# A change to a kernel

A Trainium2 kernel in Tile for eight cores. Each change is traced through the code before it is run; then its result is given, and at the end why.

## The inputs

From the reference program:

~~~python
D_MODEL = 1024
BATCH = 1
SEQ = 256
DEPTH = 1
CHUNK = 64
N_HEADS_A = 16
HEAD_A = D_MODEL // N_HEADS_A
WIDTH_A = N_HEADS_A * HEAD_A
D_DECAY_LORA = 64
D_AAA_LORA = 64
D_GATE_LORA = 160
GN_EPS = 64e-5
SPLITS_A = (WIDTH_A, WIDTH_A, WIDTH_A, D_DECAY_LORA, D_AAA_LORA, D_GATE_LORA)
COLS_A = sum(SPLITS_A)
GMLP_CHUNK = 2 * CHUNK
N_GROUPS_B = 8
GROUP_B = 128
WIDTH_B = N_GROUPS_B * GROUP_B
LN_EPS = 1e-5
N_BRANCHES = 2
IN_COLS = COLS_A + 2 * WIDTH_B + N_BRANCHES * D_MODEL
N_EXPERTS = 32
TOP_K = 4
D_FF_EXPERT = D_MODEL
SWIGLU_LIMIT = 7.0
SWIGLU_ALPHA = 1.702
MOE_BLOCK = 128
RMS_EPS = 1e-5
kernel_name = "hybrid_rwkv7_gmlp_gated_moe_block"
_drawn_inputs = setup_float32
def setup_float32(seed: int = 0) -> dict:
    key = jax.random.key(0)
    ks = jax.random.split(key, 32)
    L, D = DEPTH, D_MODEL
    f32 = jnp.float32
    def nrm(k, shape, scale):
        return jax.random.normal(k, shape, f32) * scale
    return {
        "x": jax.random.normal(ks[0], (BATCH, SEQ, D), f32),
        "norm1_g": 1.0 + nrm(ks[1], (L, D), 0.05),
        "w_in": nrm(ks[2], (L, D, IN_COLS), D ** -0.5),
        "b_gate": nrm(ks[3], (L, N_BRANCHES * D), 0.1),
        "time_mix": jax.random.uniform(ks[4], (L, COLS_A), f32),
        "w_decay_up": nrm(ks[5], (L, D_DECAY_LORA, WIDTH_A), D_DECAY_LORA ** -0.5),
        "w0": jax.random.uniform(ks[6], (L, WIDTH_A), f32, minval=-5.0, maxval=-1.0),
        "a_up": nrm(ks[7], (L, D_AAA_LORA, WIDTH_A), D_AAA_LORA ** -0.5),
        "a0": nrm(ks[8], (L, WIDTH_A), 0.1),
        "g_up": nrm(ks[9], (L, D_GATE_LORA, WIDTH_A), D_GATE_LORA ** -0.5),
        "k_k": 0.85 + nrm(ks[10], (L, WIDTH_A), 0.05),
        "k_a": 1.0 + nrm(ks[11], (L, WIDTH_A), 0.05),
        "r_k": nrm(ks[12], (L, WIDTH_A), 0.1),
        "gn_w": 1.0 + nrm(ks[13], (L, WIDTH_A), 0.05),
        "gn_b": nrm(ks[14], (L, WIDTH_A), 0.02),
        "ln_v_g": 1.0 + nrm(ks[15], (L, WIDTH_B), 0.05),
        "ln_v_b": nrm(ks[16], (L, WIDTH_B), 0.02),
        "w_spatial": nrm(ks[17], (L, N_GROUPS_B, GMLP_CHUNK, GMLP_CHUNK), GMLP_CHUNK ** -0.5),
        "b_spatial": 1.0 + nrm(ks[18], (L, N_GROUPS_B, GMLP_CHUNK), 0.1),
        "w_out": nrm(ks[19], (L, D, D), D ** -0.5),
        "norm2_g": 1.0 + nrm(ks[20], (L, D), 0.05),
        "w_router": nrm(ks[21], (L, D, N_EXPERTS), D ** -0.5),
        "b_router": nrm(ks[22], (L, N_EXPERTS), 0.01),
        "w_gate_up": nrm(ks[23], (L, N_EXPERTS, D, 2 * D_FF_EXPERT), D ** -0.5),
        "b_gate_up": nrm(ks[24], (L, N_EXPERTS, 2 * D_FF_EXPERT), 0.02),
        "w_down": nrm(ks[25], (L, N_EXPERTS, D_FF_EXPERT, D), D_FF_EXPERT ** -0.5),
        "b_down": nrm(ks[26], (L, N_EXPERTS, D), 0.02),
        "norm_f_g": 1.0 + nrm(ks[27], (D,), 0.05),
    }
def setup_float32(seed=0):
    import zlib
    import numpy as np
    out = dict(_drawn_inputs(seed))
    spreads = {}
    factors = {'a0': 2.706, 'gn_b': 3.046, 'ln_v_b': 4.28, 'b_gate_up': 5.598, 'b_down': 6.461}
    for name, (base, spread) in spreads.items():
        noise = np.random.default_rng([zlib.crc32(name.encode()), seed]).standard_normal(out[name].shape)
        drawn = base * np.exp(spread * noise) if base else spread * noise
        out[name] = __import__('jax').numpy.asarray(drawn.astype(out[name].dtype))
    for name, factor in factors.items():
        out[name] = (out[name] * factor).astype(out[name].dtype)
    return out
def setup_inputs():
    return {k: jnp.asarray(v).astype(jnp.bfloat16) for k, v in setup_float32(0).items()}
~~~

## The kernel

This version passes the check below. Parts that the changes do not touch are left out, as marked.

~~~python
import math
import concourse.bass as bass
from concourse import mybir
A8 = ("core_a", "core_b", "hbm")
GROUPS = [list(range(8))]
BF = mybir.dt.bfloat16
F32 = mybir.dt.float32
I32 = mybir.dt.int32
ALU = mybir.AluOpType
ACTF = mybir.ActivationFunctionType
CAP = 64
NEXP = 4
HC = 0.5 * math.exp(-0.5)
def input_shard_spec():
    last = (None, A8)
    return {
        "w_decay_up": (None, None, A8),
        "a_up": (None, None, A8),
        "g_up": (None, None, A8),
        "w0": last,
        "a0": last,
        "k_k": last,
        "k_a": last,
        "r_k": last,
        "gn_w": last,
        "gn_b": last,
        "ln_v_g": last,
        "ln_v_b": last,
        "w_spatial": (None, A8, None, None),
        "b_spatial": (None, A8, None),
# ... lines 31 to 36 left out
def kernel(tc, ins, outs):
    nc = tc.nc
    PE, DVE, ACT, POOL, SP = nc.tensor, nc.vector, nc.scalar, nc.gpsimd, nc.sync
    pid_sp = SP.partition_id()
    with (
        tc.sbuf_pool(name="const", bufs=1) as cp,
        tc.sbuf_pool(name="wts", bufs=18) as wp,
        tc.psum_pool(name="psum", bufs=8) as pp,
    ):
        def ps(dt=F32, tag="ps"):
            return pp.tile([128, 512 if dt == F32 else 1024], dt, name="ps", tag=tag)
        cur = [cp]
        def T(shape, dt, name):
            return cur[0].tile(shape, dt, name=name)
        def C(shape, dt, name):
            return cp.tile(shape, dt, name=name)
        stall = C([128, 8, 4], F32, "stall")
        ored8 = C([128, 8, 256], BF, "ored8")
        lred8 = C([32, 8, 32], F32, "lred8")
        h2a = C([128, 2048], BF, "h2a")
        gow = C([128, 2, 4], F32, "gow")
        cc_cm = tc.collective(replica_groups=GROUPS, shared_outs=[stall[:], ored8[:], lred8[:], h2a[:], gow[:]], sems=5)
        cc = cc_cm.__enter__()
        trig = {}
        def send(i, dst, src, **kw):
            inc = cc.remote_dma_broadcast_einops(dst, src, remote_sem=cc.sems[i], **kw)
            trig[i] = cc.last_trigger.ins
            cc.wait_inc(cc.sems[i], inc, acquire=[dst])
        s0_cm = tc.sbuf_pool(name="s0", bufs=1, side="right")
        s0p = s0_cm.__enter__()
        s1_cm = tc.sbuf_pool(name="s1", bufs=1)
        cur[0] = s1_cm.__enter__()
        def E(shape, dt, name):
            return s0p.tile(shape, dt, name=name)
        def W(nm, dt=F32):
            return cur[0].tile([128, 256], dt, name=nm, tag="w" if dt == F32 else "wb", bufs=18 if dt == F32 else 5)
        ld = SP.dma_start
        x = E([128, 2, 1024], BF, "x")
        for t in range(2):
            ld(out=x[:, t, :], in_=ins["x"][0, t * 128:(t + 1) * 128, :])
        hT = E([128, 8, 256], BF, "hT")
# ... lines 78 to 85 left out
        def load_win(nm):
            win[nm] = E([128, 8, 128], BF, "win_" + nm)
            ld(out=win[nm][:], in_=w_in[:, :, bass.ds(pid_sp * 128 + offs[nm], 128)])
        def load_vec(*nms):
            for nm in nms:
                i = ("w0", "a0", "k_k", "k_a", "r_k", "gn_w", "gn_b").index(nm)
                ld(out=prow[8 + i:9 + i, :], in_=ins[nm][0:1, :])
        wlo = E([128, 8, 288], BF, "wlo")
        ld(out=wlo[:], in_=w_in[:, :, 3072:3360])
        ld(out=prow[15:18, :], in_=ins["time_mix"][0, 0:3072].rearrange("(a c) -> a c", c=1024)[:, bass.ds(pid_sp * 128, 128)])
        ld(out=prow[18:20, :], in_=ins["time_mix"][0, 3072:3328].rearrange("(a c) -> a c", c=128))
        load_win("k")
        ld(out=prow[20:21, 0:32], in_=ins["time_mix"][0:1, 3328:3360])
        ld(out=prow[21:23, :], in_=ins["b_gate"][0, :].rearrange("(a c) -> a c", c=1024)[:, bass.ds(pid_sp * 128, 128)])
        load_vec("w0", "a0")
        load_win("r")
# ... lines 102 to 111 left out
        lnb = T([128, 128], BF, "lnb")
        ld(out=lng[:], in_=ins["ln_v_g"][0:1, :].broadcast_to([128, 128]))
        ld(out=lnb[:], in_=ins["ln_v_b"][0:1, :].broadcast_to([128, 128]))
        load_win("ga")
        gup = T([128, 2, 128], BF, "gup")
# ... lines 117 to 128 left out
        grow = T([4, 2, 256], BF, "grow")
        bgu = C([128, 2048], BF, "bgu")
        bdn = C([128, 1024], BF, "bdn")
        DVE.memset(bgu[:], 0.0)
        DVE.memset(bdn[:], 0.0)
        def late_loads():
            for t in range(2):
                for q in range(4):
                    g = t * 4 + q
                    ld(out=xg[g * 16:(g + 1) * 16, :], in_=ins["x"][0, bass.ds(pid_sp * 16 + t * 128, 16), q * 256:(q + 1) * 256])
            ld(out=wr[:], in_=ins["w_router"][0, :, :].rearrange("(k p) e -> p k e", p=128))
            ld(out=brt[:], in_=ins["b_router"][0:1, :])
            ld(out=grow[:, 0, :], in_=ins["norm2_g"][0, :].rearrange("(q f) -> q f", f=256))
            ld(out=grow[:, 1, :], in_=ins["norm_f_g"][:].rearrange("(q f) -> q f", f=256))
            ld(out=bgu[0:4, :], in_=ins["b_gate_up"][0, :, :])
            ld(out=bdn[0:4, :], in_=ins["b_down"][0, :, :])
        wgu, wdn = {}, {}
        hist = []
        def order(a, b):
            tc.add_manual_dep(a, b.name, mybir.DependencyInfo(mybir.DependencyClass.Sync, mybir.DependencyReason.DATA), reason="queue order")
        def wload(out, in_, depth=3, after=None):
            i = ld(out=out, in_=in_)
            if after is not None:
                order(i.ins, after)
            if len(hist) >= depth:
                tc.add_manual_dep(i.ins, hist[-depth].ins.name, mybir.DependencyInfo(mybir.DependencyClass.Sync, mybir.DependencyReason.DATA), reason="bounded queue")
            hist.append(i)
# ... lines 156 to 162 left out
        def load_chunk(pool, tag, i, depth=3, after=None):
            e, k = chunks[i]
            t_ = pool.tile([128, 2048], BF, name=tag, tag=tag)
            if k < 8:
                wload(t_[:], ins["w_gate_up"][0, e, k * 128:(k + 1) * 128, :], depth, after)
                wgu[e, k] = t_
            else:
                wload(t_[:].rearrange("p (a c) -> p a c", a=2), ins["w_down"][0, e, (k - 8) * 256:(k - 7) * 256, :].rearrange("(a p) c -> p a c", p=128), depth, after)
                wdn[e, k - 8] = t_
# ... lines 172 to 176 left out
        idb = C([128, 128], BF, "idb")
        idf = C([128, 128], F32, "idf")
# ... lines 179 to 196 left out
        POOL.affine_select(out=msk[:, 0:128], in_=msk[:, 0:128], compare_op=ALU.is_gt, fill=0.0, base=0, pattern=[[1, 128]], channel_multiplier=-1)
        POOL.affine_select(out=msk[:, 128:256], in_=msk[:, 128:256], compare_op=ALU.is_ge, fill=0.0, base=0, pattern=[[1, 128]], channel_multiplier=-1)
        mskl = T([128, 128], F32, "mskl")
        POOL.memset(mskl[:], 1.0)
        POOL.affine_select(out=mskl[:], in_=mskl[:], compare_op=ALU.is_gt, fill=0.0, base=0, pattern=[[-1, 128]], channel_multiplier=1)
        def newton_rsqrt(y, xin, t1, t2):
            DVE.tensor_scalar(y.bitcast(I32), xin.bitcast(I32), -0.5, float(0x5F3759DF), ALU.mult, ALU.add)
            for _ in range(2):
                DVE.scalar_tensor_tensor(t1, y, -0.5, y, ALU.mult, ALU.mult)
                DVE.tensor_mul(t2, t1, xin)
                DVE.scalar_tensor_tensor(y, t2, 1.5, y, ALU.add, ALU.mult)
        def rsq(out, in_, sc, bias, ops, n):
            DVE.tensor_scalar(out, in_, sc, bias, *ops)
            POOL.tensor_tensor(out, out, mhalf[:, 0:n], ALU.pow)
        po = T([128, 2048], BF, "po")
# ... lines 212 to 215 left out
        DVE.scalar_tensor_tensor(po[:, 1024:2048], x[:, 1, :], 1.0, x[:, 1, :], ALU.mult, ALU.mult, accum_out=ss1[:, 1:2])
        rsq(rs1[:], ss1[:], 1.0 / 1024, 1e-5, (ALU.mult, ALU.add), 2)
        g1c = T([128, 8], F32, "g1c")
        pt = ps(BF)
        PE.transpose(pt[:, 0:8], prow1[:], idb[0:8, 0:8])
        DVE.tensor_copy(g1c[:], pt[:, 0:8])
        pts = [ps(BF) for _ in range(4)]
        for k in range(8):
            for t in range(2):
                o = (k % 2) * 256 + t * 128
                PE.transpose(pts[k // 2][:, o:o + 128], x[:, t, k * 128:(k + 1) * 128], idb[:])
        for k in (0, 2, 4, 6, 1, 3, 5, 7):
            o = (k % 2) * 256
# ... lines 229 to 233 left out
        for t in range(2):
            DVE.tensor_scalar(dg[:, t, :], idf[:], rs1[:, t:t + 1], None, ALU.mult)
            PE.matmul(prs[:, t * 128:(t + 1) * 128], onesf[:, 0:128], dg[:, t, :], start=True, stop=True)
        ACT.copy(rsb[:], prs[:, 0:256])
        prm = T([128, 32], F32, "prm")
        prm2 = T([128, 16], F32, "prm2")
        P = lambda i: prm[:, i:i + 1]
        Q = lambda i: prm2[:, i:i + 1]
        pt = ps(BF)
        PE.transpose(pt[:, 0:32], prow[:], idb[0:32, 0:32])
        DVE.tensor_copy(prm[:], pt[:, 0:32])
        DVE.tensor_scalar(prm2[:, 0:2], prm[:, 8:10], 0.5, None, ALU.mult)
        DVE.tensor_scalar(prm2[:, 2:3], prm[:, 11:12], 0.5, None, ALU.mult)
        DVE.tensor_scalar(prm2[:, 3:4], prm[:, 11:12], -0.5, 1.0, ALU.mult, ALU.add)
        DVE.tensor_scalar(prm2[:, 4:10], prm[:, 15:21], -1.0, 1.0, ALU.mult, ALU.add)
        DVE.tensor_scalar(prm2[:, 10:12], prm[:, 21:23], 0.5, None, ALU.mult)
        sutr = C([128, 128], BF, "sutr")
# ... lines 251 to 257 left out
        qselb = T([4, 128], BF, "qselb")
        POOL.tensor_scalar(qselb[:], qsel[:], 0.0, None, ALU.is_equal)
        iot = C([128, CAP], F32, "iot")
        POOL.iota(iot[:], pattern=[[1, CAP]], base=0, channel_multiplier=0, allow_small_or_imprecise_dtypes=True)
        ohe = T([128, 4], F32, "ohe")
        POOL.memset(ohe[:], 0.0)
        POOL.affine_select(out=ohe[:], in_=ohe[:], compare_op=ALU.not_equal, fill=1.0, base=0, pattern=[[-1, 4]], channel_multiplier=1)
        oh1 = C([128, 4, CAP], BF, "oh1")
        POOL.tensor_copy(oh1[:], ohe[:].unsqueeze(2).broadcast_to([128, 4, CAP]))
        oh2 = C([128, 4, CAP], BF, "oh2")
        POOL.tensor_scalar(oh2[:], oh1[:], 2.0, None, ALU.mult)
        m16 = C([128, 128], F32, "m16")
        m32 = C([128, 2, 16], F32, "m32")
        def proj(dst, w, c0, cn, lo=True):
            n = 16 if lo else 8
            for i in range(n):
                PE.matmul(dst, w[:, i % 8, c0:c0 + cn], (hT, hL)[i // 8][:, i % 8, :], start=(i == 0), stop=(i == n - 1))
        def mixed(nm, w, c0, cn, pcol, lo=True):
            z = ps()
            proj(z[0:cn, 0:256], w, c0, cn, lo)
            zs = s0p.tile([128, 256], F32, name="zs", tag="zs", bufs=3)
            m = T([128, 256], F32, "zm_" + nm)
            DVE.tensor_mul(zs[0:cn, :], z[0:cn, 0:256], rsb[0:cn, :])
            ACT.activation(m[0:cn, :], zs[0:cn, :], ACTF.Copy, scale=Q(4 + pcol - 15)[0:cn, :])
            DVE.scalar_tensor_tensor(m[0:cn, 1:256], zs[0:cn, 0:255], P(pcol)[0:cn, :], m[0:cn, 1:256], ALU.mult, ALU.add)
            return m
        zl0 = mixed("l0", wlo, 0, 128, 18, False)
        zk = mixed("k", win["k"], 0, 128, 16)
        l0 = E([128, 256], BF, "l0")
        ACT.activation(l0[0:64, :], zl0[0:64, :], ACTF.Tanh)
        ACT.copy(l0[64:128, :], zl0[64:128, :])
        zr = mixed("r", win["r"], 0, 128, 15)
        kkr = T([128, 256], F32, "kkr")
# ... lines 291 to 300 left out
        thw = T([128, 256], F32, "thw")
        ACT.activation(thw[:], pw[:, 0:256], ACTF.Tanh, bias=Q(0), scale=0.5)
        tha = T([128, 256], F32, "tha")
        ACT.activation(tha[:], pa[:, 0:256], ACTF.Tanh, bias=Q(1), scale=0.5)
        rn = T([128, 256], F32, "rn")
        ssk = T([128, 256], F32, "ssk")
        nw1, nw2 = T([128, 256], F32, "nw1"), T([128, 256], F32, "nw2")
        DVE.tensor_scalar(ssk[:], pss[:, 0:256], 1e-24, None, ALU.max)
        newton_rsqrt(rn[:], ssk[:], nw1[:], nw2[:])
        zl1 = mixed("l1", wlo, 128, 128, 19, False)
        zl2 = mixed("l2", wlo, 256, 32, 20, False)
        cum = T([128, 257], F32, "cum")
        DVE.memset(cum[:, 0:1], 0.0)
        DVE.tensor_tensor_scan(cum[:, 1:257], ones256[:], thw[:], 0.0, ALU.add, ALU.add)
        mids = T([128, 4], F32, "mids")
        for c in range(2):
            DVE.tensor_scalar(mids[:, c:c + 1], cum[:, 128 * c + 64:128 * c + 65], HC, None, ALU.mult)
            DVE.tensor_scalar(mids[:, 2 + c:3 + c], cum[:, 128 * c + 64:128 * c + 65], -HC, None, ALU.mult)
        fac = T([128, 256], F32, "fac")
        POOL.tensor_scalar(fac[:], tha[:], Q(2), Q(3), ALU.mult, ALU.add)
        k2 = T([128, 256], F32, "k2")
        POOL.tensor_mul(k2[:], zk[:], fac[:])
        pvc = ps()
        PE.matmul(pvc[:, 0:256], cenf[:], zv[:], start=True, stop=True)
        vb = T([128, 256], BF, "vb")
        ACT.copy(vb[:], pvc[:, 0:256])
        def scaled(nm, lo=True):
            z = ps()
            proj(z[:, 0:256], win[nm], 0, 128, lo)
            zs = s0p.tile([128, 256], F32, name="zs", tag="zs", bufs=3)
            DVE.tensor_mul(zs[:], z[:, 0:256], rsb[:])
            return zs
        gth = {}
        def aside_g(i):
            nm = ("ga", "gb")[i]
            zs = scaled(nm, False)
            gth[nm] = T([128, 256], F32, "gth_" + nm)
            ACT.activation(gth[nm][:], zs[:], ACTF.Tanh, bias=Q(10 + i), scale=0.5)
        Pp, Pc, Pi = T([128, 256], F32, "Pp"), T([128, 256], F32, "Pc"), T([128, 256], F32, "Pi")
        for c in range(2):
            s = slice(c * 128, c * 128 + 128)
            s1 = slice(c * 128 + 1, c * 128 + 129)
            ACT.activation(Pi[:, s], cum[:, s1], ACTF.Exp, bias=mids[:, 2 + c:3 + c], scale=HC)
            ACT.activation(Pp[:, s], cum[:, s], ACTF.Exp, bias=mids[:, c:c + 1], scale=-HC)
# ... lines 345 to 402 left out
        TT, PL, PU = {}, {}, {}
# ... lines 404 to 407 left out
        def aside_ak():
            for h, c in HCs:
                hs = slice(64 * h, 64 * h + 64)
                cs = slice(c * 128, c * 128 + 128)
                pm2 = ps()
                PE.matmul(pm2[:, 0:256], kt[hs, cs], ar[hs, c, :, :].rearrange("p a t -> p (a t)"), start=True, stop=True)
                AK[h, c] = T([128, 256], BF, f"AK{h}{c}")
                DVE.tensor_mul(AK[h, c][:], pm2[:, 0:256], msk[:])
# ... lines 416 to 420 left out
        def aside_ln():
            DVE.tensor_reduce(sts[:], stall[:].rearrange("p r f -> p f r"), axis=mybir.AxisListType.X, op=ALU.add)
            DVE.tensor_scalar(mv[:, 0:4], sts[:], 1.0 / 1024, None, ALU.mult)
            DVE.tensor_mul(msq[:], mv[:, 0:2], mv[:, 0:2])
            DVE.tensor_sub(msq[:], mv[:, 2:4], msq[:])
            rsq(mv[:, 4:6], msq[:], 0.0, 1e-5, (ALU.max, ALU.add), 2)
            pt_ = ps(BF)
            PE.transpose(pt_[:, 0:128], wsp[:], idb[:])
            DVE.tensor_mul(wst[:], pt_[:, 0:128], msk[:, 128:256])
        def aside_vn():
            for t in range(2):
                DVE.tensor_scalar(zl1[:, t * 128:(t + 1) * 128], vf[:, t, :], mv[:, t:t + 1], mv[:, 4 + t:5 + t], ALU.subtract, ALU.mult)
                POOL.tensor_mul(zl1[:, t * 128:(t + 1) * 128], zl1[:, t * 128:(t + 1) * 128], lng[:])
                POOL.tensor_add(vn[:, t, :], zl1[:, t * 128:(t + 1) * 128], lnb[:])
# ... lines 435 to 449 left out
        def aside_spatial():
            psp = ps()
            for t in range(2):
                PE.matmul(psp[:, t * 128:(t + 1) * 128], vn[:, t, :], wst[:], start=True, stop=False)
                PE.matmul(psp[:, t * 128:(t + 1) * 128], onesb[0:1, :], bsp[:], start=False, stop=True)
            DVE.tensor_mul(mbs[:], psp[:, 0:256], u[:])
            POOL.tensor_add(bnv[:], bnv[:], mbs[:])
# ... lines 457 to 460 left out
        g2b = C([128, 2, 256], F32, "g2b")
        def aside_r0():
            POOL.tensor_copy(brf[:], brt[:])
            POOL.tensor_tensor(wrg, wr[:], prm[:, 23:31].unsqueeze(2).broadcast_to([128, 8, 32]), ALU.mult)
            POOL.tensor_copy(wrg2[:, :, 0:32], wrg)
            POOL.tensor_tensor(wrg2[:, :, 32:64], wrg, wrg2[:, :, 0:32], ALU.subtract)
# ... lines 467 to 472 left out
        def aside_r1():
            for hf in range(2):
                pt_ = ps(BF)
                for k in range(4):
                    PE.transpose(pt_[:, k * 128:(k + 1) * 128], wout[:, (hf * 4 + k) * 128:(hf * 4 + k + 1) * 128], idb[:])
                ACT.copy(woT[:, hf * 4:hf * 4 + 4, :].rearrange("p a b -> p (a b)"), pt_[:, 0:512])
            pt_ = ps(BF)
            for f in range(2):
                PE.transpose(pt_[:, f * 128:(f + 1) * 128], xg[:, f * 128:(f + 1) * 128], idb[:])
            for f in range(2):
                DVE.tensor_copy(xgT[:, f, :].rearrange("p (q t s) -> p q t s", q=4, t=2), pt_[:, f * 128:(f + 1) * 128].rearrange("p (t q s) -> p q t s", t=2, q=4))
        def aside_r2():
            pw_ = ps()
            for k in range(8):
                PE.matmul(pw_[:, 0:64], woT[:, k, :], wrg2[:, k, :], start=(k == 0), stop=(k == 7))
            px_ = ps()
            for q in range(4):
                for f in range(2):
                    PE.matmul(px_[0:32, 0:64], xgT[:, f, q * 32:(q + 1) * 32], wrg2[:, q * 2 + f, :], start=(q == 0 and f == 0), stop=(q == 3 and f == 1))
            DVE.tensor_scalar(wlo32[:], pw_[:, 32:64], 0.5, None, ALU.mult)
            DVE.scalar_tensor_tensor(wrp[:], pw_[:, 0:32], 0.5, wlo32[:], ALU.mult, ALU.add)
            DVE.tensor_copy(lx2[:], px_[0:32, 32:64])
            DVE.tensor_add(lx[:], px_[0:32, 0:32], lx2[:])
        def aside_r3():
            pg = ps()
            PE.matmul(pg[:], qselb[:], grow[:].rearrange("q a f -> q (a f)"), start=True, stop=True)
            ACT.copy(g2b[:].rearrange("p a f -> p (a f)"), pg[:])
            pb = ps()
            PE.matmul(pb[0:32, 0:32], onesf[0:1, 0:32], brf[:], start=True, stop=True)
            DVE.tensor_copy(brb[:], pb[0:32, 0:32])
            pm16 = ps()
            PE.matmul(pm16[:, 0:128], r16b[:], r16b[:], start=True, stop=True)
            DVE.tensor_mul(m16[:], pm16[:, 0:128], blkb[:])
            POOL.tensor_copy(m32[:], m16[:].rearrange("p (t q s) -> p t q s", t=2, q=4)[:, :, 0, :])
        w2_cm = tc.sbuf_pool(name="wts2", bufs=NW2, side="right", reuse_waits="tile")
        lnp = C([128, 1], F32, "lnp")
        eps64 = C([128, 1], F32, "eps64")
        DVE.memset(eps64[:], 64e-5)
        def second_weights():
            ACT.activation(lnp[:], eps64[:], ACTF.Ln)
            s0_cm.__exit__(None, None, None)
            wp2 = w2_cm.__enter__()
            for i in range(NW1, NW1 + NW2):
                load_chunk(wp2, "wch2", i)
# ... lines 517 to 523 left out
        for lv in range(6):
            last = lv == 5
            for c in range(2):
# ... lines 527 to 532 left out
                nt = cur[0].tile([128, 512], BF, name="pw", tag="pw", bufs=4)
# ... lines 534 to 547 left out
        for c in range(2):
# ... lines 549 to 563 left out
            if c == 0:
                pst = ps()
                for h in range(2):
                    hs = slice(64 * h, 64 * h + 64)
                    PE.matmul(pst[hs, 0:64], tk[:, 2, hs], ut[:, hs], start=True, stop=False)
                    PE.matmul(pst[hs, 0:64], tk[:, 3, hs], tk[:, 0, hs], start=False, stop=True)
                for h in range(2):
                    hs = slice(64 * h, 64 * h + 64)
                    DVE.tensor_scalar(s0[hs, hs], pst[hs, 0:64], dm[hs, :], None, ALU.mult)
            if c == 1:
                PE.matmul(y_ps[:, cs], s0[:], ar[:, c, 1, :], start=True, stop=False, skip_group_check=True)
            for h in range(2):
                hs = slice(64 * h, 64 * h + 64)
                yo = y_ps[hs, cs]
                PE.matmul(yo, ut[:, hs], AB[h, c][:, 128:256], start=(c == 0), stop=False, skip_group_check=True)
                PE.matmul(yo, tk[:, c, hs], AK[h, c][:, 128:256], start=False, stop=True, skip_group_check=True)
        for f in (aside_ln, aside_vn, aside_spatial):
            f()
# ... lines 582 to 587 left out
        rstd = Pp
        ACT.activation(rstd[:], pvar[:, 0:256], ACTF.Ln, bias=eps64[:], scale=1.0 / 64)
        ACT.activation(rstd[:], rstd[:], ACTF.Exp, scale=-0.5)
        mT = T([128, 256], BF, "mT")
        mF = Pc
        for t in range(2):
            s = slice(t * 128, t * 128 + 128)
            DVE.tensor_mul(yw[:, s], yw[:, s], rstd[:, s])
            DVE.tensor_add(mT[:, s], yw[:, s], bnv[:, s])
        POOL.tensor_add(mF[:], yw[:], bnv[:])
        def warm(n):
            pw_ = ps()
            for _ in range(n):
                PE.matmul(pw_[:], idb[:], bdn[:, 0:512], start=True, stop=True)
        warm(7)
        for t in range(2):
            for h in range(2):
# ... lines 605 to 607 left out
                if h:
                    ACT.mul(d, pw_[:], 0.5)
                else:
                    DVE.tensor_scalar(d, pw_[:], 0.5, None, ALU.mult)
        plp = ps()
# ... lines 613 to 615 left out
        DVE.tensor_copy(lpart[:], plp[:, 0:64])
        send(2, lred8[:], lpart[:], rearrange="R (S p) (t e) -> S (t p) R e", sizes={"p": 16, "t": 2})
        send(1, ored8[:], po[:], rearrange="R (S p) (g f) -> S (g p) R f", sizes={"p": 16, "g": 8})
        lsum = T([32, 32], F32, "lsum")
        DVE.tensor_reduce(lsum[:], lred8[:].rearrange("p r e -> p e r"), axis=mybir.AxisListType.X, op=ALU.add)
        lg0 = C([32, 32], F32, "lg0")
        DVE.tensor_add(lg0[:], lsum[:], lx[:])
        def gather8(src8, extra=None):
            pr_ = ps()
            if extra is not None:
                PE.matmul(pr_[:, 0:256], (idb if extra.dtype == BF else idf)[:], extra[:], start=True, stop=False)
            for r in range(8):
                PE.matmul(pr_[:, 0:256], idb[:], src8[:, r, :], start=(r == 0 and extra is None), stop=(r == 7))
            return pr_
        x1 = C([128, 256], F32, "x1")
        warm(9)
        px1 = gather8(ored8, xg)
        def rms(psrc, src, gi, dst, ro=None):
            ssx = T([128, 1], F32, "ssx%d" % gi)
            ACT.activation(junk2[:, 0:256], psrc[:, 0:256], ACTF.Square, accum_out=ssx[:])
            if src is not None:
                DVE.tensor_copy(src[:], psrc[:, 0:256])
            pss_ = ps()
            PE.matmul(pss_[:, 0:1], m16[:], ssx[:], start=True, stop=True, skip_group_check=True)
            rr_ = T([128, 1], F32, "rrx%d" % gi)
            if ro is not None:
                PE.matmul(pss_[0:32, 1:2], m32[:].rearrange("p a b -> p (a b)"), ssx[:], start=True, stop=True, skip_group_check=True)
            rsq(rr_[:], pss_[:, 0:1], 1.0 / 1024, 1e-5, (ALU.mult, ALU.add), 1)
            if ro is not None:
                DVE.tensor_scalar(ro[:], pss_[0:32, 1:2], 1.0 / 1024, 1e-5, ALU.mult, ALU.add)
                POOL.tensor_tensor(ro[:], ro[:], mhalf[0:32, 0:1], ALU.pow)
            DVE.scalar_tensor_tensor(dst[:], psrc[:, 0:256] if src is None else src[:], rr_[:], g2b[:, gi, :], ALU.mult, ALU.mult)
        h2bf = C([128, 256], BF, "h2bf")
        r32 = C([32, 1], F32, "r32")
        rms(px1, x1, 0, h2bf, r32)
        send(3, h2a[:], h2bf[:], repeat="R (g p) f -> S (R p) (g f)", sizes={"p": 16, "g": 8})
        s1_cm.__exit__(None, None, None)
        w3_cm = tc.sbuf_pool(name="wts3", bufs=NW3, reuse_waits="tile")
        wp3 = w3_cm.__enter__()
        for i in range(NW1 + NW2, NW1 + NW2 + 3):
            load_chunk(wp3, "wch3", i, 2, trig[1])
        m_cm = tc.sbuf_pool(name="moe", bufs=1, reuse_waits="tile")
        cur[0] = m_cm.__enter__()
        lg = T([32, 32], F32, "lg")
        DVE.scalar_tensor_tensor(lg[:], lg0[:], r32[:], brb[:], ALU.mult, ALU.add)
        t8 = T([32, 8], F32, "t8")
        DVE.max(t8[:], lg[:])
        nmx = T([32, 1], F32, "nmx")
        DVE.tensor_scalar(nmx[:], t8[:, 0:1], -1.0, None, ALU.mult)
        ex = T([32, 32], F32, "ex")
        ACT.activation(ex[:], lg[:], ACTF.Exp, bias=nmx[:], scale=1.0)
        t4 = T([32, 8], F32, "t4")
        DVE.tensor_copy(t4[:, 0:4], t8[:, 0:4])
# ... lines 669 to 676 left out
        DVE.tensor_scalar(gsum[:], gsum[:], 2.0, None, ALU.mult)
        DVE.reciprocal(gsum[:], gsum[:])
        gt = T([32, 32], F32, "gt")
        DVE.tensor_scalar(gt[:], gx[:], gsum[:], None, ALU.mult)
        send(4, gow[:], gt[:], rearrange="R (t p) (S e) -> S (R p) t e", sizes={"t": 2, "p": 16, "e": 4})
        for i in range(NW1 + NW2 + 3, NW1 + NW2 + NW3):
            load_chunk(wp3, "wch3", i, 3, trig[4])
        for i in range(NW1 + NW2 + NW3, len(chunks)):
            load_chunk(wp, "wch", i)
        cc_cm.__exit__(None, None, None)
        mred8 = T([128, 8, 256], BF, "mred8")
        oall = T([128, 2048], BF, "oall")
        cc_cm = tc.collective(replica_groups=GROUPS, shared_outs=[mred8[:], oall[:]], sems=2)
        cc = cc_cm.__enter__()
        warm(12)
        gof = gow[:].rearrange("p t e -> p (t e)")
        mk = T([128, 8], BF, "mk")
        DVE.tensor_scalar(mk[:], gof, 0.0, None, ALU.is_gt)
        pps = ps()
        PE.matmul(pps[:, 0:8], sutr[:], mk[:], start=True, stop=False, skip_group_check=True)
        PE.matmul(pps[:, 4:8], onesb[:], mk[:, 0:4], start=False, stop=True, skip_group_check=True)
        off = T([128, 8], F32, "off")
        DVE.tensor_scalar(off[:], mk[:], -4096.0, 4096.0, ALU.mult, ALU.add)
        pos = T([128, 8], F32, "pos")
        DVE.tensor_add(pos[:], off[:], pps[:, 0:8])
        pct = ps()
        for t in range(2):
            PE.matmul(pct[:, 0:4], onesb[:], mk[:, t * 4:t * 4 + 4], start=(t == 0), stop=(t == 1))
        full = T([128, 1], I32, "full")
        DVE.tensor_reduce(full[:], pct[:, 0:4], axis=mybir.AxisListType.X, op=ALU.max)
        sl = T([128, 8, CAP], BF, "sl")
        slg = T([128, 8, CAP], BF, "slg")
        xsT = T([128, 8, 256], BF, "xsT")
        def place():
            DVE.tensor_tensor(sl[:], pos[:].unsqueeze(2).broadcast_to([128, 8, CAP]), iot[:].unsqueeze(1).broadcast_to([128, 8, CAP]), ALU.is_equal)
            POOL.tensor_tensor(slg[:], sl[:], gof.unsqueeze(2).broadcast_to([128, 8, CAP]), ALU.mult)
            for k2_ in range(4):
                px = ps()
                for j in range(2):
                    k = k2_ * 2 + j
                    for t in range(2):
                        PE.matmul(px[:, j * 256:(j + 1) * 256], h2a[:, t * 1024 + k * 128:t * 1024 + (k + 1) * 128], sl[:, t * 4:(t + 1) * 4, :].rearrange("p e c -> p (e c)"), start=(t == 0), stop=(t == 1))
                d = xsT[:, k2_ * 2:k2_ * 2 + 2, :].rearrange("p a b -> p (a b)")
                if k2_ % 2:
                    ACT.copy(d, px[:])
                else:
                    DVE.tensor_copy(d, px[:])
        place()
        nfull = nc.values_load(full[0:1, 0:1], min_val=0, max_val=256)
        sgT = T([128, 4, 256], BF, "sgT")
        def gate_slots():
            pt3 = ps(BF)
            for e in range(NEXP):
                for t in range(2):
                    for h in range(2):
                        PE.transpose(pt3[64 * h:64 * h + 64, e * 256 + t * 128:e * 256 + (t + 1) * 128], slg[:, t * 4 + e, :], idb[:])
            DVE.tensor_copy(sgT[:, 0:2, :].rearrange("p a b -> p (a b)"), pt3[:, 0:512])
            ACT.copy(sgT[:, 2:4, :].rearrange("p a b -> p (a b)"), pt3[:, 512:1024])
        ysel = T([128, 4, 512], BF, "ysel")
        ats = {}
        def up_bias(ov):
            hg = [ps(), ps()]
            for gu in range(2):
                for ft in range(8):
                    PE.matmul(hg[gu][:, ft * 64:(ft + 1) * 64], bgu[:, ft * 256 + gu:(ft + 1) * 256:2], ov, start=(ft == 0), stop=False, skip_group_check=True)
            return hg
        def up_part(hg, w, xk, last):
            for gu in range(2):
                for ft in range(8):
                    PE.matmul(hg[gu][:, ft * 64:(ft + 1) * 64], w[:, ft * 256 + gu:(ft + 1) * 256:2], xk, start=False, stop=last, skip_group_check=True)
        def glu(hg):
            g1 = cur[0].tile([128, 512], BF, name="g1_", tag="g1_", bufs=2)
            th = cur[0].tile([128, 512], BF, name="th_", tag="th_", bufs=2)
            u1 = cur[0].tile([128, 512], BF, name="u1_", tag="u1_", bufs=2)
            at = cur[0].tile([128, 8, 64], BF, name="at_", tag="at_", bufs=2)
            af = at[:].rearrange("p a b -> p (a b)")
            for hh in range(2):
                s = slice(hh * 256, hh * 256 + 256)
                DVE.tensor_scalar(g1[:, s], hg[0][:, s], 7.0, None, ALU.min)
                ACT.activation(th[:, s], g1[:, s], ACTF.Tanh, scale=0.851)
                DVE.tensor_scalar(u1[:, s], hg[1][:, s], 7.0, -7.0, ALU.min, ALU.max)
                DVE.scalar_tensor_tensor(u1[:, s], u1[:, s], 1.0, g1[:, s], ALU.add, ALU.mult)
                DVE.scalar_tensor_tensor(af[:, s], th[:, s], 1.0, u1[:, s], ALU.add, ALU.mult)
            return at
        hv = [slice(64 * h, 64 * h + 64) for h in range(2)]
        def down_bias(ov):
            yp = ps()
            for h in range(2):
                PE.matmul(yp[hv[h], :], ov, bdn[:, h * 512:(h + 1) * 512], start=True, stop=False, skip_group_check=True)
            return yp
        def down_part(yp, a2, w, last):
            for j in range(2):
                for h in range(2):
                    PE.matmul(yp[hv[h], :], a2[:, j, :], w[:, j * 1024 + h * 512:j * 1024 + (h + 1) * 512], start=False, stop=last and j == 1, skip_group_check=True)
        def evac(yp, e):
            DVE.tensor_copy(ysel[:, e, 0:256], yp[:, 0:256])
            ACT.copy(ysel[:, e, 256:512], yp[:, 256:512])
        def up(e):
            hg = up_bias(oh1[:, e, :])
            for k in range(8):
                up_part(hg, wgu[e, k], xsT[:, k, e * CAP:(e + 1) * CAP], k == 7)
            ats[e] = glu(hg)
        def down(e):
            yp = down_bias(oh2[:, e, :])
            for f in range(4):
                down_part(yp, ats[e][:, 2 * f:2 * f + 2, :], wdn[e, f], f == 3)
            evac(yp, e)
        for e in range(NEXP):
            up(e)
            if e:
                down(e - 1)
            else:
                gate_slots()
        comb = {(t, h): ps() for t in range(2) for h in range(2)}
        def combine(e, sgv, more=False):
            for t in range(2):
                for h in range(2):
                    hv = slice(64 * h, 64 * h + 64)
                    PE.matmul(comb[t, h][:], sgv[hv, t * 128:(t + 1) * 128], ysel[hv, e, :], start=(e == 0 and not more), stop=(e == NEXP - 1), skip_group_check=True)
        for e in range(NEXP - 1):
            combine(e, sgT[:, e, :])
        down(NEXP - 1)
        combine(NEXP - 1, sgT[:, NEXP - 1, :])
        with tc.If(nfull > CAP, preferred_fallthrough_block=False):
            with tc.For_i(0, 256 // CAP - 1):
                DVE.tensor_scalar(pos[:], pos[:], -float(CAP), None, ALU.add)
                place()
                gate_slots()
                with tc.For_i(0, NEXP) as ei:
                    xe = T([128, 8, CAP], BF, "xe")
                    sge = T([128, 256], BF, "sge")
                    ohe1, ohe2 = T([128, CAP], BF, "ohe1"), T([128, CAP], BF, "ohe2")
                    DVE.tensor_copy(xe[:], xsT[:, :, bass.ds(ei * CAP, CAP)])
                    DVE.tensor_copy(sge[:], sgT[:].rearrange("p e t -> p (e t)")[:, bass.ds(ei * 256, 256)])
                    DVE.tensor_copy(ohe1[:], oh1[:].rearrange("p e c -> p (e c)")[:, bass.ds(ei * CAP, CAP)])
                    DVE.tensor_copy(ohe2[:], oh2[:].rearrange("p e c -> p (e c)")[:, bass.ds(ei * CAP, CAP)])
                    hg = up_bias(ohe1[:])
                    with tc.For_i(0, 8) as k:
                        w_ = wp.tile([128, 2048], BF, name="wch", tag="wch")
                        ld(out=w_[:], in_=ins["w_gate_up"][0, bass.ds(ei, 1), bass.ds(k * 128, 128), :].rearrange("a p c -> (a p) c"))
                        xk = T([128, CAP], BF, "xk")
                        DVE.tensor_copy(xk[:], xe[:].rearrange("p k c -> p (k c)")[:, bass.ds(k * CAP, CAP)])
                        up_part(hg, w_, xk[:], False)
                    at = glu(hg)
                    yp = down_bias(ohe2[:])
                    with tc.For_i(0, 4) as f:
                        w_ = wp.tile([128, 2048], BF, name="wch", tag="wch")
                        ld(out=w_[:].rearrange("p (a c) -> p a c", a=2), in_=ins["w_down"][0, bass.ds(ei, 1), bass.ds(f * 256, 256), :].rearrange("o (a p) c -> p (o a) c", p=128))
                        a2 = T([128, 2, CAP], BF, "a2")
                        DVE.tensor_copy(a2[:].rearrange("p j c -> p (j c)"), at[:].rearrange("p f c -> p (f c)")[:, bass.ds(f * 2 * CAP, 2 * CAP)])
                        down_part(yp, a2, w_, False)
                    evac(yp, 0)
                    combine(0, sge[:], True)
        pm_ = T([128, 2048], BF, "pm_")
        for t in range(2):
            for h in range(2):
                d = pm_[:, t * 1024 + h * 512:t * 1024 + (h + 1) * 512]
                if h:
                    ACT.copy(d, comb[t, h][:])
                else:
                    DVE.tensor_copy(d, comb[t, h][:])
        send(0, mred8[:], pm_[:], rearrange="R (S p) (g f) -> S (g p) R f", sizes={"p": 16, "g": 8})
        px2 = gather8(mred8, x1)
        ob = T([128, 256], BF, "ob")
        rms(px2, None, 1, ob)
        send(1, oall[:], ob[:], repeat="R (g p) f -> S (R p) (g f)", sizes={"p": 16, "g": 8})
        cc_cm.__exit__(None, None, None)
        SP.dma_start(out=outs[0][0].rearrange("(t p) c -> p t c", p=128), in_=oall[:].rearrange("p (t c) -> p t c", t=2))
        m_cm.__exit__(None, None, None)
        w3_cm.__exit__(None, None, None)
        w2_cm.__exit__(None, None, None)
~~~

## The check

Each version is built for the chip and then run in the instruction-level simulator with its race detector on. The run must end, and the outputs must be finite and agree with the reference within bounds. A version can fail by a data race, a semaphore race, a deadlock, NaN or inf, wrong values, a read of memory that it has not written, or a refusal by the build. The simulator fills memory that was never written with NaN and refuses most reads of bytes that still belong to an earlier tile. Tile gives a tile its slot at its first write; tiles of one tag take their slots in the order in which the code first writes them, while other ready work may be reordered; a deadlock over slots is found when the kernel is built.

## Change 1, to the kernel above

~~~diff
--- before.py
+++ after.py
@@ -62,6 +62,11 @@
             inc = cc.remote_dma_broadcast_einops(dst, src, remote_sem=cc.sems[i], **kw)
             trig[i] = cc.last_trigger.ins
             cc.wait_inc(cc.sems[i], inc, acquire=[dst])
+        incs = {}
+        def push(i, dst, src, **kw):
+            incs[i] = cc.remote_dma_broadcast_einops(dst, src, remote_sem=cc.sems[i], **kw)
+        def arrive(i, dst):
+            cc.wait_inc(cc.sems[i], incs[i], acquire=[dst])
         s0_cm = tc.sbuf_pool(name="s0", bufs=1, side="right")
         s0p = s0_cm.__enter__()
         s1_cm = tc.sbuf_pool(name="s1", bufs=1)
@@ -267,6 +272,8 @@
         oh2 = C([128, 4, CAP], BF, "oh2")
         POOL.tensor_scalar(oh2[:], oh1[:], 2.0, None, ALU.mult)
         m16 = C([128, 128], F32, "m16")
+        ordr = C([128, 128], BF, "ordr")
+        POOL.tensor_copy(ordr[:].rearrange("k (g c p) -> k g c p", g=4, c=2), idb[:].rearrange("k (c g p) -> k g c p", g=4, c=2))
         m32 = C([128, 2, 16], F32, "m32")
         def proj(dst, w, c0, cn, lo=True):
             n = 16 if lo else 8
@@ -635,6 +642,8 @@
             ACT.activation(junk2[:, 0:256], psrc[:, 0:256], ACTF.Square, accum_out=ssx[:])
             if src is not None:
                 DVE.tensor_copy(src[:], psrc[:, 0:256])
+            sg_ = T([128, 256], F32, "sg%d" % gi)
+            DVE.tensor_tensor(sg_[:], psrc[:, 0:256] if src is None else src[:], g2b[:, gi, :], ALU.mult)
             pss_ = ps()
             PE.matmul(pss_[:, 0:1], m16[:], ssx[:], start=True, stop=True, skip_group_check=True)
             rr_ = T([128, 1], F32, "rrx%d" % gi)
@@ -644,7 +653,7 @@
             if ro is not None:
                 DVE.tensor_scalar(ro[:], pss_[0:32, 1:2], 1.0 / 1024, 1e-5, ALU.mult, ALU.add)
                 POOL.tensor_tensor(ro[:], ro[:], mhalf[0:32, 0:1], ALU.pow)
-            DVE.scalar_tensor_tensor(dst[:], psrc[:, 0:256] if src is None else src[:], rr_[:], g2b[:, gi, :], ALU.mult, ALU.mult)
+            DVE.tensor_scalar(dst[:], sg_[:], rr_[:], None, ALU.mult)
         h2bf = C([128, 256], BF, "h2bf")
         r32 = C([32, 1], F32, "r32")
         rms(px1, x1, 0, h2bf, r32)
@@ -686,9 +695,16 @@
         cc_cm.__exit__(None, None, None)
         mred8 = T([128, 8, 256], BF, "mred8")
         oall = T([128, 2048], BF, "oall")
-        cc_cm = tc.collective(replica_groups=GROUPS, shared_outs=[mred8[:], oall[:]], sems=2)
+        cc_cm = tc.collective(replica_groups=GROUPS, shared_outs=[mred8[:], oall[:]], sems=4)
         cc = cc_cm.__enter__()
-        warm(12)
+        bT = T([128, NEXP, 16], F32, "bT")
+        pbt = ps()
+        for gu in range(2):
+            for ft in range(8):
+                j = (gu * 8 + ft) * NEXP
+                PE.matmul(pbt[:, j:j + NEXP], bgu[:, ft * 256 + gu:(ft + 1) * 256:2], oh1[:, :, 0], start=True, stop=True)
+        DVE.tensor_copy(bT[:], pbt[:, 0:16 * NEXP].rearrange("p (j e) -> p e j", e=NEXP))
+        warm(10)
         gof = gow[:].rearrange("p t e -> p (t e)")
         mk = T([128, 8], BF, "mk")
         DVE.tensor_scalar(mk[:], gof, 0.0, None, ALU.is_gt)
@@ -734,27 +750,28 @@
             ACT.copy(sgT[:, 2:4, :].rearrange("p a b -> p (a b)"), pt3[:, 512:1024])
         ysel = T([128, 4, 512], BF, "ysel")
         ats = {}
-        def up_bias(ov):
-            hg = [ps(), ps()]
+        def up_part(hg, w, xk, first, last):
             for gu in range(2):
                 for ft in range(8):
-                    PE.matmul(hg[gu][:, ft * 64:(ft + 1) * 64], bgu[:, ft * 256 + gu:(ft + 1) * 256:2], ov, start=(ft == 0), stop=False, skip_group_check=True)
-            return hg
-        def up_part(hg, w, xk, last):
-            for gu in range(2):
-                for ft in range(8):
-                    PE.matmul(hg[gu][:, ft * 64:(ft + 1) * 64], w[:, ft * 256 + gu:(ft + 1) * 256:2], xk, start=False, stop=last, skip_group_check=True)
-        def glu(hg):
+                    PE.matmul(hg[gu][:, ft * 64:(ft + 1) * 64], w[:, ft * 256 + gu:(ft + 1) * 256:2], xk, start=(first and ft == 0), stop=last, skip_group_check=True)
+        def glu(hg, bias):
             g1 = cur[0].tile([128, 512], BF, name="g1_", tag="g1_", bufs=2)
             th = cur[0].tile([128, 512], BF, name="th_", tag="th_", bufs=2)
             u1 = cur[0].tile([128, 512], BF, name="u1_", tag="u1_", bufs=2)
+            g0 = cur[0].tile([128, 512], BF, name="g0_", tag="g0_", bufs=2)
+            u0 = cur[0].tile([128, 512], BF, name="u0_", tag="u0_", bufs=2)
             at = cur[0].tile([128, 8, 64], BF, name="at_", tag="at_", bufs=2)
+            def biased(dst, gu, hh):
+                v = slice(hh * 256, hh * 256 + 256)
+                DVE.tensor_tensor(dst[:, v].rearrange("p (f c) -> p f c", c=64), hg[gu][:, v].rearrange("p (f c) -> p f c", c=64), bias[:, gu * 8 + hh * 4:gu * 8 + hh * 4 + 4].unsqueeze(2).broadcast_to([128, 4, 64]), ALU.add)
             af = at[:].rearrange("p a b -> p (a b)")
             for hh in range(2):
                 s = slice(hh * 256, hh * 256 + 256)
-                DVE.tensor_scalar(g1[:, s], hg[0][:, s], 7.0, None, ALU.min)
+                biased(g0, 0, hh)
+                DVE.tensor_scalar(g1[:, s], g0[:, s], 7.0, None, ALU.min)
                 ACT.activation(th[:, s], g1[:, s], ACTF.Tanh, scale=0.851)
-                DVE.tensor_scalar(u1[:, s], hg[1][:, s], 7.0, -7.0, ALU.min, ALU.max)
+                biased(u0, 1, hh)
+                DVE.tensor_scalar(u1[:, s], u0[:, s], 7.0, -7.0, ALU.min, ALU.max)
                 DVE.scalar_tensor_tensor(u1[:, s], u1[:, s], 1.0, g1[:, s], ALU.add, ALU.mult)
                 DVE.scalar_tensor_tensor(af[:, s], th[:, s], 1.0, u1[:, s], ALU.add, ALU.mult)
             return at
@@ -772,10 +789,10 @@
             DVE.tensor_copy(ysel[:, e, 0:256], yp[:, 0:256])
             ACT.copy(ysel[:, e, 256:512], yp[:, 256:512])
         def up(e):
-            hg = up_bias(oh1[:, e, :])
+            hg = [ps(), ps()]
             for k in range(8):
-                up_part(hg, wgu[e, k], xsT[:, k, e * CAP:(e + 1) * CAP], k == 7)
-            ats[e] = glu(hg)
+                up_part(hg, wgu[e, k], xsT[:, k, e * CAP:(e + 1) * CAP], k == 0, k == 7)
+            ats[e] = glu(hg, bT[:, e, :])
         def down(e):
             yp = down_bias(oh2[:, e, :])
             for f in range(4):
@@ -787,16 +804,34 @@
                 down(e - 1)
             else:
                 gate_slots()
-        comb = {(t, h): ps() for t in range(2) for h in range(2)}
-        def combine(e, sgv, more=False):
-            for t in range(2):
+        comb = {(t, c): ps() for t in range(2) for c in range(2)}
+        pm = [T([128, 2, 512], BF, "pm%d" % c) for c in range(2)]
+        def combine(e, sgv, cs, first=False):
+            seen = set()
+            for t, h, c in ((0, 0, 0), (1, 1, 0), (0, 1, 0), (1, 0, 0), (0, 0, 1), (1, 1, 1), (0, 1, 1), (1, 0, 1)):
+                if c in cs:
+                    PE.matmul(comb[t, c][:, h * 256:(h + 1) * 256], sgv[hv[h], t * 128:(t + 1) * 128], ysel[hv[h], e, c * 256:(c + 1) * 256], start=(first and (t, c) not in seen), stop=(e == NEXP - 1), skip_group_check=True)
+                    seen.add((t, c))
+        def partial(c):
+            DVE.tensor_copy(pm[c][:, 0, :], comb[0, c][:])
+            ACT.copy(pm[c][:, 1, :], comb[1, c][:])
+        for e in range(NEXP - 1):
+            combine(e, sgT[:, e, :], (0, 1), e == 0)
+        e = NEXP - 1
+        yps = [ps(), ps()]
+        for c in range(2):
+            v = slice(c * 256, c * 256 + 256)
+            for h in range(2):
+                PE.matmul(yps[c][hv[h], 0:256], oh2[:, e, :], bdn[:, h * 512 + c * 256:h * 512 + c * 256 + 256], start=True, stop=False, skip_group_check=True)
+            for f in range(8):
                 for h in range(2):
-                    hv = slice(64 * h, 64 * h + 64)
-                    PE.matmul(comb[t, h][:], sgv[hv, t * 128:(t + 1) * 128], ysel[hv, e, :], start=(e == 0 and not more), stop=(e == NEXP - 1), skip_group_check=True)
-        for e in range(NEXP - 1):
-            combine(e, sgT[:, e, :])
-        down(NEXP - 1)
-        combine(NEXP - 1, sgT[:, NEXP - 1, :])
+                    o = (f % 2) * 1024 + h * 512 + c * 256
+                    PE.matmul(yps[c][hv[h], 0:256], ats[e][:, f, :], wdn[e, f // 2][:, o:o + 256], start=False, stop=(f == 7), skip_group_check=True)
+                if c == 1 and f == 5:
+                    combine(e, sgT[:, e, :], (0,))
+            ACT.copy(ysel[:, e, v], yps[c][:, 0:256])
+        partial(0)
+        combine(e, sgT[:, e, :], (1,))
         with tc.If(nfull > CAP, preferred_fallthrough_block=False):
             with tc.For_i(0, 256 // CAP - 1):
                 DVE.tensor_scalar(pos[:], pos[:], -float(CAP), None, ALU.add)
@@ -805,19 +840,21 @@
                 with tc.For_i(0, NEXP) as ei:
                     xe = T([128, 8, CAP], BF, "xe")
                     sge = T([128, 256], BF, "sge")
-                    ohe1, ohe2 = T([128, CAP], BF, "ohe1"), T([128, CAP], BF, "ohe2")
+                    ohe2, bTe = T([128, CAP], BF, "ohe2"), T([128, 16], F32, "bTe")
                     DVE.tensor_copy(xe[:], xsT[:, :, bass.ds(ei * CAP, CAP)])
                     DVE.tensor_copy(sge[:], sgT[:].rearrange("p e t -> p (e t)")[:, bass.ds(ei * 256, 256)])
-                    DVE.tensor_copy(ohe1[:], oh1[:].rearrange("p e c -> p (e c)")[:, bass.ds(ei * CAP, CAP)])
+                    DVE.tensor_copy(bTe[:], bT[:].rearrange("p e j -> p (e j)")[:, bass.ds(ei * 16, 16)])
                     DVE.tensor_copy(ohe2[:], oh2[:].rearrange("p e c -> p (e c)")[:, bass.ds(ei * CAP, CAP)])
-                    hg = up_bias(ohe1[:])
+                    hg = [ps(), ps()]
+                    for gu in range(2):
+                        DVE.memset(hg[gu][:], 0.0)
                     with tc.For_i(0, 8) as k:
                         w_ = wp.tile([128, 2048], BF, name="wch", tag="wch")
                         ld(out=w_[:], in_=ins["w_gate_up"][0, bass.ds(ei, 1), bass.ds(k * 128, 128), :].rearrange("a p c -> (a p) c"))
                         xk = T([128, CAP], BF, "xk")
                         DVE.tensor_copy(xk[:], xe[:].rearrange("p k c -> p (k c)")[:, bass.ds(k * CAP, CAP)])
-                        up_part(hg, w_, xk[:], False)
-                    at = glu(hg)
+                        up_part(hg, w_, xk[:], False, False)
+                    at = glu(hg, bTe)
                     yp = down_bias(ohe2[:])
                     with tc.For_i(0, 4) as f:
                         w_ = wp.tile([128, 2048], BF, name="wch", tag="wch")
@@ -826,22 +863,25 @@
                         DVE.tensor_copy(a2[:].rearrange("p j c -> p (j c)"), at[:].rearrange("p f c -> p (f c)")[:, bass.ds(f * 2 * CAP, 2 * CAP)])
                         down_part(yp, a2, w_, False)
                     evac(yp, 0)
-                    combine(0, sge[:], True)
-        pm_ = T([128, 2048], BF, "pm_")
-        for t in range(2):
-            for h in range(2):
-                d = pm_[:, t * 1024 + h * 512:t * 1024 + (h + 1) * 512]
-                if h:
-                    ACT.copy(d, comb[t, h][:])
-                else:
-                    DVE.tensor_copy(d, comb[t, h][:])
-        send(0, mred8[:], pm_[:], rearrange="R (S p) (g f) -> S (g p) R f", sizes={"p": 16, "g": 8})
-        px2 = gather8(mred8, x1)
+                    combine(0, sge[:], (0, 1))
+            partial(0)
+        partial(1)
+        for c in range(2):
+            push(c, mred8[64 * c:64 * c + 64], pm[c][:].rearrange("p t f -> p (t f)"), rearrange="R (S p) (g f) -> S (g p) R f", sizes={"p": 16, "g": 4})
+        px2 = ps()
+        PE.matmul(px2[:, 0:256], idf[:], x1[:], start=True, stop=False, skip_group_check=True)
+        for c in range(2):
+            arrive(c, mred8[64 * c:64 * c + 64])
+            for r in range(8):
+                PE.matmul(px2[:, 0:256], ordr[64 * c:64 * c + 64, :], mred8[64 * c:64 * c + 64, r, :], start=False, stop=(c == 1 and r == 7), skip_group_check=True)
         ob = T([128, 256], BF, "ob")
         rms(px2, None, 1, ob)
-        send(1, oall[:], ob[:], repeat="R (g p) f -> S (R p) (g f)", sizes={"p": 16, "g": 8})
+        for t in range(2):
+            push(2 + t, oall[:, t * 1024:(t + 1) * 1024], ob[64 * t:64 * t + 64], repeat="R (g p) f -> S (R p) (g f)", sizes={"p": 16, "g": 4})
+        for t in range(2):
+            arrive(2 + t, oall[:, t * 1024:(t + 1) * 1024])
+            SP.dma_start(out=outs[0][0, t * 128:(t + 1) * 128, :], in_=oall[:, t * 1024:(t + 1) * 1024])
         cc_cm.__exit__(None, None, None)
-        SP.dma_start(out=outs[0][0].rearrange("(t p) c -> p t c", p=128), in_=oall[:].rearrange("p (t c) -> p t c", t=2))
         m_cm.__exit__(None, None, None)
         w3_cm.__exit__(None, None, None)
         w2_cm.__exit__(None, None, None)
~~~

### Trace

1. Hunks in order.
 - `push`/`arrive` split `send`.
 - `ordr` [128,128] BF joins the const pool, filled by POOL from `idb`.
 - `rms` gains `sg_` (1 KiB per partition), with the scale applied last.
 - The second collective goes from 2 to 4 semaphores.
 - `bT` [128,4,16] is built from a PSUM tile `pbt`; `warm(12)` becomes `warm(10)`.
 - `up_bias` goes; `up_part` gains `first`; `glu` gains `bias` and tags `g0_`, `u0_`.
 - `comb` is keyed (t, c); `pm` is two tiles; the last expert's down projection is split into `yps[0]`, `yps[1]`.
 - The overflow loop takes `bTe` and a zero memset of `hg`, and the If block around it takes `partial(0)`.
 - The tail uses four pushes, a permuting gather and two output DMAs.

2. `ordr`. `idb` is made and used by `PE.transpose` well before this line. The source view `k (c g p) -> k g c p` gives ordr[k, g*32+c*16+p] = 1 at k = c*64+g*16+p. POOL touches only SBUF here, which is legal.

3. `rms`. `sg_` = value × g2b and then × `rr_` is the same product in another order. For gi=1 the ACT Square and the DVE multiply both read the `px2` bank. The Trainium skill's PSUM page makes ACT against DVE reads of one bank a collision. Both are accesses to one tile, so Tile serializes the pair. For gi=0 the multiply reads `src`, which the preceding `tensor_copy` wrote.

4. `bT`. Each of 16 matmuls writes 4 columns at j = (gu*8+ft)*4, from 0 through 60. Every one has `start=True`, which clears the bank's bits but not its data, and nothing accumulates later, so earlier columns stay. `oh1[:, :, 0]` is one-hot in the row, giving out[f,e] = bgu[e, ft*256+gu+2f]. The copy turns (j e) into (e j), so `bias[:, gu*8+hh*4 : +4]` covers ft = 0..3 for hh=0 and 4..7 for hh=1, which are columns 0:256 and 256:512 of `hg[gu]`. The view is [128,4,64] against a broadcast [128,4,64], with one PSUM input and one SBUF input. Legal.

5. Does `hg` still begin properly without the bias matmul? At k=0, `start=(first and ft == 0)` clears the bank; ft 1..7 find clear bits and overwrite. k=1..7 accumulate, and k=7 stops. The two `hg` tiles are separate banks.
 In the overflow loop nothing starts, but `DVE.memset(hg[gu][:], 0.0)` precedes. A set bit adds to 0 and a clear bit overwrites, so both states agree. The PSUM page lists this idiom for trn2.

6. `comb` and start flags at e=0. (t,h,c)=(0,0,0) starts bank comb[0,0], columns 0:256. (1,1,0) starts comb[1,0], columns 256:512. (0,1,0) and (1,0,0) do not start; their columns have clear bits and are overwritten. The same holds for c=1. e=1, 2 and 3 add. The name `hv` is now the outer list, indexed `hv[h]`.

7. Row tiles. h=0 uses rows 0-63 and h=1 rows 64-127, and both now write one bank, where before each h had its own. The PSUM page warns that writes from different row tiles into one bank at the same time collide. Can #1 (h0, comb[0,0]) overlap #3 (h1, comb[0,0])? #2 sits between them on #3's own rows, so #3 streams behind #2. The TensorE page has matmuls ending in program order, so #1 ends no later than #2. #2 and #4 share comb[1,0] with #3 between. The concurrent pairs, #1/#2 and #3/#4, are on different banks. The #8-to-next-#1 step stays in h0. The order therefore avoids the overlap, apart from drain time, which no line bounds.

8. Last expert. `yps[c]` takes partitions 0-63 and 64-127, columns 0:256; each h starts its own quadrants. f=0..7 uses `wdn[e, f // 2]` at (f%2)*1024+h*512+c*256, the same bytes as `down_part`. `combine(e, ..., (0,))` at c=1, f=5 reads ysel columns 0:256, written by the ACT copy that ended c=0. `partial(0)` follows it and `combine(.., (1,))` follows the second copy.

9. Slots. Four `comb` plus two `yps` is 6 of 8; hg(3) is freed by `glu`, which needs nothing later on PE. In the overflow loop comb 4 + hg 2 + yp 1 = 7. No cycle appears.

10. The If block. It adds to both c halves without a start, so `partial(0)` runs again inside it; `partial(1)` runs once after it. If the branch is skipped, `pm[0]` already holds the result.

11. Tail mapping. `pm[c]` column (t, h, f) gives g = 2t+h, landing at mred8 row 64c+16g+p. `ordr` sends it to output row 32g+16c+p = (4t+2h+c)*16+p, which is x1's layout with q = 2h+c. Shapes: source [128, 4*256], destination [64, 8, 256]. The `arrive(c, ...)` call acquires the same half that is read.

12. `px2`. It starts with a K=128 `idf` matmul; then come eight K=64 matmuls on rows 0-63 and eight on rows 64-127, all into one bank. Between r=7 of c=0 and r=0 of c=1 stands only `arrive(1, ...)`. If the second half has landed early, that pair could overlap on different row tiles: a possible conflict, dependent on arrival time. The sum is otherwise right. This one stays open; the wait on `cc.sems[1]` usually separates the pair but proves nothing.

13. Output. Semaphore indices are 0..3 with `sems=4`, one push each, so no count can mix. ob[64t..] with g=4 gives oall[(R p), t*1024 + q*256 + f]. Each output DMA reads only the half acquired by its own `arrive`, inside the collective. Space: the moe pool grows by about 5 KiB; its total cannot be formed because lines are left out.

14. Weighing. Layouts, flags, slots and semaphores all agree. The riskiest new access is `px2` shared by two row tiles (step 12), a timing-dependent bank conflict, with the `comb` pairing behind it. The closest closing line is `arrive(c, mred8[64 * c:64 * c + 64])`. The forecast is a pass, with B as the main alternative.

Verdict before the run: it passes the check (chance of passing: 63 in 100).

### Result

The version failed with a data race.

~~~text
concourse.bass_interp.WorkerRaceCondition: Worker process crashed during simulation: 1 (exit code 1), 2 (exit code 1), 3 (exit code 1), 4 (exit code 1), 5 (exit code 1), 6 (exit code 1), 7 (exit code 1), 8 (exit code 1)
Worker 1 raised bass_rust.PsumBankConflict: PSUM bank conflict (core 0): PE WRITE(ps_1898) and the earlier PE WRITE(ps_1898) both use PSUM bank 2, partitions 0-31, and nothing orders them: the earlier instruction is PE instruction #1924 and engine PE is only synchronized with PE instructions through #1630. PSUM collision: two Tensor Engine matmuls from different row tiles (stationary operands at SBUF partitions 0 and 64, tiling mode 64x128) write the same PSUM bank quadrant (partitions 0-127 and 0-127) without ordering. The PE array runs different row tiles of one tiling mode concurrently; on  [cut]
Prior Instruction I-1904 :  PE Matmult out=[dt.float32@ps_1898_set:[[512, 128], [1, 256]]] in=[dt.bfloat16@ysel_1215_set:[[2048, 64], [1, 256]], dt.bfloat16@sgT_1214_set:[[1024, 64], [1, 128]]] start_tensor_calc=True stop_tensor_calc=False tile_size=(64, 128) tile_position=(0, 0) ldweights=False  layer=timed_kernel
Current Instruction I-1906 :  PE Matmult out=[dt.float32@ps_1898_set+256:[[512, 128], [1, 256]]] in=[dt.bfloat16@ysel_1215_set+131072:[[2048, 64], [1, 256]], dt.bfloat16@sgT_1214_set+65536:[[1024, 64], [1, 128]]] start_tensor_calc=False stop_tensor_calc=False tile_size=(64, 128) tile_position=(64, 0) ldweights=False  layer=timed_kernel
Prior Instruction Traceback:
File "kernel.py", line 819, in kernel
combine(e, sgT[:, e, :], (0, 1), e == 0)
File "kernel.py", line 813, in combine
PE.matmul(comb[t, c][:, h * 256:(h + 1) * 256], sgv[hv[h], t * 128:(t + 1) * 128], ysel[hv[h], e, c * 256:(c + 1) * 256], start=(first and (t, c) not in seen), stop=(e == NEXP - 1), skip_group_check=True)
Curren
~~~

## Trying a fix

Step 7 found this: I-1904 (position (0, 0), `ysel` rows 0-63) and I-1906 (position (64, 0)) both write `ps_1898`, bank 2, and queue order alone does not order row tiles. Step 12 names the same slip in `px2`; both are mended.

~~~diff
--- before.py
+++ after.py
@@ -275,4 +275,7 @@
         ordr = C([128, 128], BF, "ordr")
         POOL.tensor_copy(ordr[:].rearrange("k (g c p) -> k g c p", g=4, c=2), idb[:].rearrange("k (c g p) -> k g c p", g=4, c=2))
+        ordz = C([128, 128], BF, "ordz")
+        DVE.memset(ordz[0:64, :], 0.0)
+        DVE.tensor_copy(ordz[64:128, :], ordr[64:128, :])
         m32 = C([128, 2, 16], F32, "m32")
         def proj(dst, w, c0, cn, lo=True):
@@ -805,15 +808,14 @@
             else:
                 gate_slots()
-        comb = {(t, c): ps() for t in range(2) for c in range(2)}
+        comb = {(t, h): ps() for t in range(2) for h in range(2)}
         pm = [T([128, 2, 512], BF, "pm%d" % c) for c in range(2)]
         def combine(e, sgv, cs, first=False):
-            seen = set()
             for t, h, c in ((0, 0, 0), (1, 1, 0), (0, 1, 0), (1, 0, 0), (0, 0, 1), (1, 1, 1), (0, 1, 1), (1, 0, 1)):
                 if c in cs:
-                    PE.matmul(comb[t, c][:, h * 256:(h + 1) * 256], sgv[hv[h], t * 128:(t + 1) * 128], ysel[hv[h], e, c * 256:(c + 1) * 256], start=(first and (t, c) not in seen), stop=(e == NEXP - 1), skip_group_check=True)
-                    seen.add((t, c))
+                    PE.matmul(comb[t, h][:, c * 256:(c + 1) * 256], sgv[hv[h], t * 128:(t + 1) * 128], ysel[hv[h], e, c * 256:(c + 1) * 256], start=(first and c == 0), stop=(e == NEXP - 1), skip_group_check=True)
         def partial(c):
-            DVE.tensor_copy(pm[c][:, 0, :], comb[0, c][:])
-            ACT.copy(pm[c][:, 1, :], comb[1, c][:])
+            for h in range(2):
+                DVE.tensor_copy(pm[c][:, 0, h * 256:(h + 1) * 256], comb[0, h][:, c * 256:(c + 1) * 256])
+                ACT.copy(pm[c][:, 1, h * 256:(h + 1) * 256], comb[1, h][:, c * 256:(c + 1) * 256])
         for e in range(NEXP - 1):
             combine(e, sgT[:, e, :], (0, 1), e == 0)
@@ -874,5 +876,5 @@
             arrive(c, mred8[64 * c:64 * c + 64])
             for r in range(8):
-                PE.matmul(px2[:, 0:256], ordr[64 * c:64 * c + 64, :], mred8[64 * c:64 * c + 64, r, :], start=False, stop=(c == 1 and r == 7), skip_group_check=True)
+                PE.matmul(px2[:, 0:256], ordz[:] if c else ordr[0:64, :], mred8[:, r, :] if c else mred8[0:64, r, :], start=False, stop=(c == 1 and r == 7), skip_group_check=True)
         ob = T([128, 256], BF, "ob")
         rms(px2, None, 1, ob)
~~~

Each `comb` bank now takes only row tile h. In `px2` the second half uses all rows with zeros over the first half, so no matmul starts at row 64; `aside_spatial` already mixes K=128 and K=1 in one bank. Both halves of `c` share a bank, so Tile must order `partial(0)` before the last `combine`. `ordz` adds 256 bytes per partition to an unknown total. A hidden fault in the four pushes is the main remaining risk. Chance of passing: 77 in 100.

The patched version passed the check.

The run confirms that the patched version as a whole passes; it was not run on a chip. The patch cures the `comb` fault. It gives up an overlap: the copies in `partial(0)` read the banks that the last `combine(e, sgT[:, e, :], (1,))` writes, so Tile orders them. No run reported `px2` or tested its hunk alone, so that hunk is not proven.

## Why change 1 failed

The rule, in the Trainium skill's PSUM page: different row tiles may not access one PSUM bank at the same time, and software must synchronize them. Before the change `comb[t, h]` gave each row tile its own bank.

A chip may be exposed as well: the page reports error 1004 for such writes at 4 or more fp32 columns, and these have 256. Whether writes with this spacing collide on a chip has not been measured here.

The trace in hindsight. Step 7 found the place and closed it wrongly. It argued that "#2 sits between them on #3's own rows, so #3 streams behind #2" and that ordered ends keep #1 clear of #3. In-order completion does not show that #1 has ended before #3 starts writing, and the step itself conceded "apart from drain time, which no line bounds", then moved on. In the failing version `combine` has no synchronization between the two writes of a bank: no other engine reads or writes `comb[t, c]` there. That was visible in the printed tuple order.

Step 12 suspected the same rule in `px2`, between r=7 of c=0 and r=0 of c=1, but rested it on arrival time. The patched version no longer has that pair of row tiles: its c=1 matmuls span all 128 rows.

Step 14 ranked `px2` above the `comb` pairing, which is the one that failed, and called `arrive(c, ...)` the nearest closing line. By default `wait_inc` executes nothing; this core's later accesses to the acquired buffer wait for the count. The c=1 matmuls wait for the peers' data, but that wait says nothing about whether the c=0 matmuls have ended.

To carry over. When a change regroups matmuls from different row tiles, such as 64-row operands at partitions 0 and 64, check that no two row tiles of one tiling mode write the same quadrant of one PSUM bank without a real synchronization; alternating banks in the TensorE queue does not supply it.
